# A change to a kernel

A Trainium2 kernel in raw Bass. Each change is traced through the code before it is run; then its result is given, and at the end why.

## The inputs

From the reference program:

~~~python
D_MODEL = 1024
BATCH = 1
SEQ = 512
DEPTH = 2
N_META = 16
N_A_LAYERS = DEPTH // 2
N_B_LAYERS = DEPTH - N_A_LAYERS
NORM_EPS = 1e-6
GDN_QK_HEADS = 8
GDN_V_HEADS = 16
GDN_DK = 128
GDN_DV = 128
GDN_CONV = 4
GDN_CHUNK = 64
GDN_QK_W = GDN_QK_HEADS * GDN_DK
GDN_V_W = GDN_V_HEADS * GDN_DV
GDN_CONV_W = 2 * GDN_QK_W + GDN_V_W
GDN_IN_W = GDN_CONV_W + GDN_V_W + 2 * GDN_V_HEADS
MLA_HEADS = 16
MLA_NOPE = 128
MLA_ROPE = 64
MLA_V = 128
MLA_Q_RANK = 256
MLA_KV_RANK = 128
MLA_QK = MLA_NOPE + MLA_ROPE
MLA_V_W = MLA_HEADS * MLA_V
MLA_IN_W = MLA_Q_RANK + MLA_V_W
ROPE_THETA = 10000.0
Q_BLOCK = 128
DEPTH_2 = 1
CTX_LEN = 256
GRID_W = 64
EPS = 1e-6
MIX_WIDTH = D_MODEL
GLA_WIDTH = MIX_WIDTH // 2
DIFF_WIDTH = MIX_WIDTH - GLA_WIDTH
GLA_HEADS = 4
GLA_DV = GLA_WIDTH // GLA_HEADS
GLA_DK = GLA_DV // 2
GLA_QK = GLA_HEADS * GLA_DK
GLA_GATE_RANK = 16
GLA_GATE_NORM = 16.0
GLA_CHUNK = 64
DIFF_HEADS = 4
DIFF_DV = DIFF_WIDTH // DIFF_HEADS
DIFF_DH = DIFF_DV // 2
def setup_inputs(seed=0):
    out = dict(first_inputs(seed))
    for name, value in second_inputs(seed + 1).items():
        if name != "x":
            out[name + "_2"] = value
    return out
def setup_inputs(seed=0):
    import zlib
    import numpy as np
    out = dict(_drawn_inputs(seed))
    spreads = {}
    factors = {'post_norm': 2.68,
     'gdn_out_norm': 2.867,
     'kv_norm': 4.585,
     'kv_latent_norm': 3.91,
     'mla_q_latent_norm': 8.0,
     'ctx_2': 2.813,
     'b_mod_2': 7.285,
     'norm1_g_2': 8.0,
     'gla_gate_up_2': 3.482,
     'gla_gate_bias_2': 8.0,
     'gla_norm_g_2': 8.0,
     'diff_q_norm_g_2': 8.0,
     'diff_k_norm_g_2': 8.0,
     'diff_lambda_q_2': 64.0,
     'diff_lambda_k_2': 8.0,
     'diff_norm_g_2': 64.0,
     'norm2_g_2': 8.0}
    for name, (base, spread) in spreads.items():
        noise = np.random.default_rng([zlib.crc32(name.encode()), seed]).standard_normal(out[name].shape)
        drawn = base * np.exp(spread * noise) if base else spread * noise
        out[name] = __import__('jax').numpy.asarray(drawn.astype(out[name].dtype))
    for name, factor in factors.items():
        out[name] = (out[name] * factor).astype(out[name].dtype)
    return out
~~~

## The kernel

This version passes the check below. Parts that the changes do not touch are left out, as marked.

~~~python
from contextlib import ExitStack
import concourse.bass as bass
import numpy as np
from concourse import mybir
F32 = mybir.dt.float32
ALU = mybir.AluOpType
ACT = mybir.ActivationFunctionType
AX = mybir.AxisListType
P = 128
D = 1024
KD = D // P
SEQ = 512
N_META = 16
# ... lines 14 to 30 left out
FFN = 2816
KF = FFN // P
# ... lines 33 to 35 left out
SLOT = 2048
# ... lines 37 to 86 left out
MASK_W = (2 * GLA_LV + 1) * 32
# ... lines 88 to 117 left out
REUSED = {
# ... lines 119 to 123 left out
    "lam_s": ("vk_d", 40), "dnx": ("st_d", 40), "drope": ("sqo_d", 0), "dmx": ("sq_d", 8), "da": ("gincl_d", 8),
    "osq": ("dmin_d", 40), "oss_d": ("qk_d", 8), "dmerge": ("nprep", 8), "gabs": ("attn_d", 8),
 "gde": ("invP", 48), "kdd_d": ("invT", 96), "snap_d": ("conv", 32),
    "mo0": ("go0", 32), "mo1": ("go1", 32), "mo2": ("go2", 32), "mo3": ("go3", 32), "mout": ("gout", 8),
# ... lines 128 to 134 stand in the diff
    def __init__(self, eng, sem):
        self.eng, self.sem, self.base, self.n = eng, sem, 0, 0
    def link(self, ins):
# ... lines 138 to 144 left out
def two_blocks(nc, t):
    ctx = ExitStack()
    with ctx:
# ... lines 148 to 153 left out
        hn_all = sb("hn_all", KD * TOK2)
        big = sb("big", KF * SEQ)
        ring = sb("ring", 4 * SLOT)
# ... lines 157 to 160 left out
        scr = sb("scr", SCR_N)
        PS = ctx.enter_context(nc.psum_tensor("PS", [P, 8, 512], F32))
# ... lines 163 to 165 left out
        ident = const("ident")
        ones = const("ones")
        hT = res[:, :].rearrange("p (k n) -> p k n", k=KD)
        hn = hn_all[:, 0:KD * L].rearrange("p (k n) -> p k n", k=KD)
# ... lines 170 to 172 left out
        yq = hn_all[:, 0:KD * SEQ].rearrange("p (k n) -> p k n", k=KD)
        slot = [ring[:, s * SLOT:(s + 1) * SLOT] for s in range(4)]
# ... lines 175 to 196 left out
        rstd0 = scr[:, 12 * D:12 * D + L]
# ... lines 198 to 251 left out
        def beside(i, l, part):
# ... lines 253 to 256 left out
            own = lambda name: [(name, i, 0, 1)]
# ... lines 258 to 314 left out
        def up(name, n):
            return s[name], n + REUSED.get(name, (None, 0))[1] + (name in CREDITED)
# ... lines 317 to 322 left out
        def wslot(k, n, kt=KD):
            return slot[k][:, 0:kt * n].rearrange("p (k n) -> p k n", k=kt)
        act_link = dve_link = None
        block = ctx.enter_context(nc.Block())
        def gemm_out_sp(sp, n, w, free_a, free_b):
# ... lines 328 to 330 left out
            for k in range(4):
                sp.dma_start(wslot(k, P, 16), wv[:, :, k * P:(k + 1) * P]).then_inc(s[n + "o%d" % k], 16)
            for k in range(4):
                sp.wait_ge(*up(n + "out", k + 1))
                sp.dma_start(wslot(k, P, 16), wv[:, :, (4 + k) * P:(5 + k) * P]).then_inc(s[n + "o%d" % k], 16)
# ... lines 336 to 366 left out
        def gemm_out_act(act, n, y, shape, bank, beside=None):
            for m in range(KD):
                b = 2 * (m % 2)
                act.wait_ge(*up(n + "out", m + 1))
                nc.scalar.activation(shape(y[:, m, :]), bank(b), ACT.Copy).then_inc(s[n + "out_ev"], 1)
# ... lines 372 to 379 left out
        def gemm_out_dve(dve, n, gain, y, h, width):
# ... lines 381 to 397 left out
            for m in range(KD):
# ... lines 399 to 401 left out
                nc.vector.tensor_tensor(h[:, m, :], h[:, m, :], gtmp[:, m, 0:width], ALU.add).then_inc(s[n + "res"], 1)
        hx = hT[:, :, N_META:L]
# ... lines 404 to 466 left out
        def mla_sp(sp):
# ... lines 468 to 486 left out
            for p in range(2, PAIRS):
                sp.wait_ge(*up("pj", last_piece(2 * p - 3)))
# ... lines 489 to 492 left out
            for k in range(8):
                if k % 2 == 0 and k < 4:
                    sp.wait_ge(*up("pj", last_piece(13) if k == 0 else len(PIECES)))
                if k >= 4:
                    sp.wait_ge(*up("mout", k - 3))
                sp.dma_start(wslot(k % 4, P, 16), wv[:, :, k * P:(k + 1) * P]).then_inc(s["mo%d" % (k % 4)], 16)
        def mla_pe(pe):
# ... lines 500 to 527 left out
            def piece(h, kind, part=None):
# ... lines 529 to 532 left out
                if n > 1 and part != 1:
                    pe.wait_ge(*up("pev", n - 1))
# ... lines 535 to 556 left out
                ins.then_inc(s["pj"], 1)
# ... lines 558 to 571 left out
            def score(n, q):
                j = n % 2
                if q == 0:
                    pe.wait_ge(*up("ex", order_no(n, 2)))
                elif n > 0:
                    pe.wait_ge(*up("ex", order_no(n - 1, 0 if q == 2 else q)))
# ... lines 578 to 581 left out
                ins.then_inc(s["sc"], 1)
            def turn(n, q):
                pe.wait_ge(*up("pn", order_no(n, q)))
                b = 4 if q % 2 else 5
                if 4 * n + (TILES - 1 - q) >= 2:
                    pe.wait_ge(*up("pt", order_no(n, q) - 2))
                for k in range(q + 1):
                    ins = nc.tensor.transpose(PS[:, b, k * P:(k + 1) * P], pr_b[q][:, N_META + k * P:N_META + (k + 1) * P],
                                              ident)
                for m, at in {3: (), 2: ((2, 384),), 1: ((3, 256), (1, 384)), 0: ((0, 128),)}[q]:
                    ins = nc.tensor.transpose(PS[0:N_META, b, at:at + P], pr_b[m][:, 0:N_META], ident)
                ins.then_inc(s["tr"], 1)
# ... lines 594 to 598 left out
            def early(m, a, b):
                if a == 0:
                    pe.wait_ge(*up("mo%d" % m, 16))
                    if m == 0:
                        pe.wait_ge(*up("pev", len(PIECES)))
                    else:
                        pe.wait_ge(*up("ex", order_no(15, 0)))
                out_rows(m, range(a, b))
            for n in range(MLA_HEADS):
                nxt = n + 1 < MLA_HEADS
                pe.wait_ge(*up("pev", last_piece(n)))
# ... lines 610 to 641 left out
                pe.wait_ge(*up("pt", 4 * n + 4))
# ... lines 643 to 672 left out
        def mla_act(act):
# ... lines 674 to 683 left out
            A(two(lat0), halves(0), ACT.Copy).then_inc(s["lat"], 1)
            A(two(latsq0), halves(0), ACT.Square).then_inc(s["latsq"], 1)
            for k in range(2):
                act.wait_ge(*up("md_mm", 3 + k))
                A(latq[:, k, :], PS[:, 4 + k, :], ACT.Copy).then_inc(s["lat"], 1)
                A(latsqq[:, k, :], PS[:, 4 + k, :], ACT.Square).then_inc(s["latsq"], 1)
            act.wait_ge(*up("krf", 1))
            A(two(krr), halves(2), ACT.Copy).then_inc(s["krr"], 1)
            act.wait_ge(*up("lms", 1))
            A(two(latr0), halves(0), ACT.Ln, bias=eps).then_inc(s["lrl"], 1)
            A(latrq, PS[:, 4, :], ACT.Ln, bias=eps).then_inc(s["lrl"], 1)
            act.wait_ge(*up("lrl", 1))
            A(latr0, latr0, ACT.Exp, scale=-0.5).then_inc(s["lrs"], 1)
            act.wait_ge(*up("lrl", 2))
            A(latrq, latrq, ACT.Exp, scale=-0.5).then_inc(s["lrs"], 1)
            def piece(h, kind):
                p, j = divmod(h, 2)
                act.wait_ge(*up("pj", piece_no(h, kind)))
# ... lines 702 to 715 left out
                ins.then_inc(s["pev"], 1)
            def soft(n, q):
                k = 4 * (n % 2) + q
                act.wait_ge(*up("mx", order_no(n, q)))
                if n > 0:
                    act.wait_ge(*up("tr", 4 * (n - 1) + (4, 3, 2, 3)[q]))
                A(pr_b[q], scores(q), ACT.Exp, bias=nms[:, k:k + 1], scale=MLA_SCALE, accum_out=psum_[:, k:k + 1])\
                    .then_inc(s["ex"], 1)
            def turned(n, q):
                act.wait_ge(*up("tr", order_no(n, q)))
# ... lines 726 to 732 left out
                ins.then_inc(s["pt"], 1)
# ... lines 734 to 766 left out
        def mla_dve(dve):
# ... lines 768 to 789 left out
            def rotate(h):
                dve.wait_ge(*up("pj", piece_no(h, "qr")))
                V.tensor_tensor(qr_b[h % 2], PS[:, 7, :], rope[:, N_META:L], ALU.mult).then_inc(s["pev"], 1)
            def maximum(n, q):
                k = 4 * (n % 2) + q
                dve.wait_ge(*up("sc", order_no(n, q)))
# ... lines 796 to 798 left out
                V.tensor_scalar(nms[:, k:k + 1], nm[:, k:k + 1], -MLA_SCALE, None, ALU.mult).then_inc(s["mx"], 1)
            def normalise(n, q):
                k = 4 * (n % 2) + q
                dve.wait_ge(*up("ex", order_no(n, q)))
                link(V.reciprocal(prec[:, k:k + 1], psum_[:, k:k + 1]))
                V.tensor_scalar(pr_b[q], pr_b[q], prec[:, k:k + 1], None, ALU.mult).then_inc(s["pn"], 1)
# ... lines 805 to 826 left out
        modb = mod[:, :].rearrange("p (t c) -> p t c", c=2)
# ... lines 828 to 831 left out
        MSH1, MSC1, MG1, MSH2, MSC2, MG2 = (KD * k for k in range(6))
# ... lines 833 to 836 left out
        T2 = scr[:, 11264:11264 + TAB2_W - MASK_W]
        acos, asin, starts = T2[:, 0:SEQ], T2[:, SEQ:2 * SEQ], T2[:, 2 * SEQ:2 * SEQ + TOK2]
# ... lines 839 to 865 left out
        Elv = [big[:, 4096 + k * D:4096 + (k + 1) * D] for k in range(2)]
# ... lines 867 to 874 left out
        hid = big[:, :].rearrange("p (k n) -> p k n", k=KF)
        sgb = [scr[:, 12288 + k * SEQ:12288 + (k + 1) * SEQ] for k in range(4)]
        xm2 = hn_all[:, 0:KD * SEQ].rearrange("p (k n) -> p k n", k=KD)
# ... lines 878 to 885 stand in the diff
                    (2848, 256, "dv"), (1024, 256, "gr"), (1280, 256, "gr")]
        IN_TILES = []
        seen = {}
# ... lines 889 to 979 left out
        def b2_sp(sp):
            sp.wait_ge(*up("mout", KD))
            sp.wait_ge(*up("mres", KD))
            def in_slot(n):
                at, w, _ = IN_SLOTS[n]
                sp.dma_start(wslot(n % 4, w), w2v[:, :, at:at + w]).then_inc(s["ii%d" % (n % 4)], 16)
# ... lines 986 to 995 left out
            sp.dma_start(T2, t["tables2"][:, MASK_W:TAB2_W]).then_inc(s["tab2_in"], 16)
            sp.dma_start(masks, t["tables2"][:, 0:MASK_W]).then_inc(s["tab2_in"], 16)
            for n in range(4, len(IN_SLOTS)):
                sp.wait_ge(*up("ti", last_tile[n - 4] + 1))
                in_slot(n)
            wo = t["w_out_2"][0].rearrange("(k p) n -> p k n", p=P)
# ... lines 1002 to 1040 stand in the diff
            for k in range(KD):
                pe.wait_ge(*up("sq2_d", k + 2))
                ins = mm(PS[:, 0, :], const("mean_d"), sq2[:, k, CTX:TOK2], start=(k == 0), stop=(k == KD - 1))
            ins.then_inc(s["ms2"], 1)
            def tile(n, ka, kb):
                sl, kind, m, _ = IN_TILES[n]
                w = wslot(sl % 4, IN_SLOTS[sl][1])
# ... lines 1048 to 1196 left out
            def turn(u):
                pe.wait_ge(*up("da", u + 1))
                if u >= 1:
                    pe.wait_ge(*up("dat", u))
                    pe.wait_ge(*up("doe", u))
                for b in range(6):
                    ins = nc.tensor.transpose(scores128(6)[:, b * P:(b + 1) * P], E_b[u % 2][0][:, b * P:(b + 1) * P], ident)
                ins.then_inc(s["dtr"], 1)
# ... lines 1205 to 1218 left out
            def rows_out(m, ks):
                sl = m // 2
                for k in ks:
                    ins = mm(PS[:, MBANK[m % 4], :], wslot(sl % 2, 256)[:, k, (m % 2) * P:(m % 2 + 1) * P], mix[:, k, :],
                             start=(k == 0), stop=(k == KD - 1))
                if ks[-1] == KD - 1:
                    ins.then_inc(s["wo_mm"], 1)
# ... lines 1226 to 1232 left out
            part = {"tile": tile, "lam": lam, "glog": glog, "diag": diag, "lv_b": lv_b, "ktr": ktr, "gds": gds, "out": out,
                    "gms": gms, "ms": ms, "perm": perm, "score": score, "turn": turn, "value": value,
                    "merge_a": merge_a, "mixed": mixed}
            for x in ORDER:
                part.get(x[0], skip)(*x[1:])
# ... lines 1238 to 1242 left out
                pe.wait_ge(*up("x1_d", m - 3))
                rows_out(m, range(KD))
            for k in range(KD):
# ... lines 1246 to 1283 stand in the diff
            A = nc.scalar.activation
            chain = Chain(act, s["act_chain3"])
            link = chain.link
            for k in range(KD):
                act.wait_ge(*up("mres", k + 1))
                A(sq2[:, k, CTX:TOK2], hx[:, k, :], ACT.Square).then_inc(s["sq2_d"], 1)
# ... lines 1290 to 1293 left out
            for k in range(KD):
                for c in range(2):
                    act.wait_ge(*up("mt_d", 2 * k + c + 1))
                    x = slice(CTX, TOK2) if c == 0 else slice(0, CTX)
                    A(xm[:, k, x], mtmp[:, k, x], ACT.Identity, bias=modb[:, MSH1 + k, c:c + 1]).then_inc(s["xm_d"], 1)
            act.wait_ge(*up("lam_s", 1))
            A(lame, lame, ACT.Exp).then_inc(s["lam_e"], 1)
            def tile(n, ka, kb):
# ... lines 1302 to 1306 left out
                if kind == "dv":
                    if n == DV0:
                        act.wait_ge(*up("gds", 10))
                    ins = A(dv[:, m, idx * 256:(idx + 1) * 256], PS[:, b, 0:256], ACT.Copy)
                elif kind == "gv":
                    ins = A(gv[:, m, idx * 256:(idx + 1) * 256], PS[:, b, 0:256], ACT.Copy)
                elif kind == "gq":
                    ins = A(gq[:, idx, :], PS[:, b, :], ACT.Copy, scale=0.125)
                elif kind == "gr":
                    if n == GR0:
                        act.wait_ge(*up("gfin", 1))
                    ins = A(gr[:, idx, :], PS[:, b, :], ACT.Copy)
                elif kind == "dq":
                    ins = A(dq[:, idx, :], PS[:, b, :], ACT.Copy)
                else:
                    o = down if kind == "down" else (gk if kind == "gk" else dk)[:, idx, :]
                    ins = A(two(o), PS[:, b:b + 2, 0:TOK2 // 2], ACT.Copy)
# ... lines 1324 to 1338 left out
            def ktr(z, part):
                b = pair_bank("ktr", 2 * z + part)
                act.wait_ge(*up("gktr", 2 * z + part + 1))
                act.wait_ge(*up(*(("gds", 5) if z == 1 else ("gscan", 4))))
                A(knat2[:, 6 * part:6 * part + 6, :].rearrange("p (b u) n -> p b (u n)", b=2), PS[:, b:b + 2, 0:3 * P],
                  ACT.Copy).then_inc(s["knat2_d"], 1)
# ... lines 1345 to 1371 left out
            def sq(j):
                if j == 2:
                    act.wait_ge(*up("dnx", 4))
                if j == 3:
                    act.wait_ge(*up("gfin", 1))
# ... lines 1377 to 1401 left out
            def turn(u):
                act.wait_ge(*up("dtr", u + 1))
                if u >= 2:
                    act.wait_ge(*up("dpv", u - 1))
                A(aT_b[u % 2], scores128(6)[:, 0:TOK2], ACT.Copy).then_inc(s["dat"], 1)
            def value(u):
                h, q = divmod(u, 4)
                act.wait_ge(*up("dpv", u + 1))
                A(mix[:, 4 + h, q * P:(q + 1) * P], PS[:, 7, 256:384], ACT.Copy).then_inc(s["doe"], 1)
            def gated():
                act.wait_ge(*up("te", NT_IN))
                A(gr, gr, ACT.Silu).then_inc(s["gsil"], 1)
# ... lines 1414 to 1417 left out
            part = {"tile": tile, "glog": glog, "sig_a": sig_a, "kd_a": kd_a, "ktr": ktr, "lv_a": lv_a, "lv_c": lv_c,
                    "out": out, "gms": gms, "sq": sq, "ln": ln, "soft": soft, "turn": turn, "value": value, "gated": gated,
                    "merge_b": merge_b}
            for x in ORDER:
                part.get(x[0], skip)(*x[1:])
            for k in range(KD):
                act.wait_ge(*up("x1_d", k + 1))
                A(sq3[:, k, :], hx[:, k, :], ACT.Square).then_inc(s["sq3_d"], 1)
            act.wait_ge(*up("ms3", 1))
            link(A(rs3, PS[:, 6, :], ACT.Ln, bias=eps))
            A(rs3, rs3, ACT.Exp, scale=-0.5).then_inc(s["rs3_d"], 1)
# ... lines 1429 to 1444 stand in the diff
            link = chain.link
            TT = V.tensor_tensor
            dve.wait_ge(*up("side_ev", SIDES))
            link(TT(modb, modb, cols("bmod").rearrange("p (t o) -> p t o", o=1).broadcast_to([P, 48, 2]), ALU.add))
            link(V.tensor_scalar(A1, modb[:, MSC1:MSC1 + KD, :], 1.0, None, ALU.add))
            link(V.tensor_scalar(A2, modb[:, MSC2:MSC2 + KD, 0], 1.0, None, ALU.add))
            TT(A1, A1, cols("n1g").rearrange("p (t o) -> p t o", o=1).broadcast_to([P, KD, 2]), ALU.mult)
            TT(A2, A2, cols("n2g"), ALU.mult)
# ... lines 1453 to 1456 left out
            for k in range(KD):
                for c in range(2):
                    x = slice(CTX, TOK2) if c == 0 else slice(0, CTX)
                    src = hx[:, k, :] if c == 0 else ctxT[:, k, :]
# ... lines 1461 to 1463 left out
            link(TT(lamp, lamq, lamk, ALU.mult))
            V.tensor_reduce(lame, lamp, AX.X, ALU.add).then_inc(s["lam_s"], 1)
            def lam():
                dve.wait_ge(*up("lam_mm", 1))
                V.tensor_scalar(nlam, PS[:, pair_bank("lam", 0), 0:1], 0.2, -1.0, ALU.add, ALU.mult).then_inc(s["lam_d"], 1)
            def sig_a(z):
                dve.wait_ge(*up("glog_e", 2 * z + 2))
                link(V.tensor_scalar(Yt[:, z], Y[:, z], -1.0, None, ALU.mult))
                TT(Yt[:, z], Yt[:, z], Y[:, z], ALU.min).then_inc(s["gabs"], 1)
            def sig_b(z):
                dve.wait_ge(*up("gln", z + 1))
                dve.wait_ge(*up("tab2_in", 32))
                link(V.scalar_tensor_tensor(out=Y[:, z], in0=Y[:, z], scalar=0.0, in1=Yt[:, z], op0=ALU.min, op1=ALU.subtract))
                link(V.tensor_scalar(Y[:, z], Y[:, z], 1.0 / 16, None, ALU.mult))
                step = 1 if z == 0 else -1
                for k in range(2):
                    V.tensor_tensor_scan(cum[:, z, k, ::step], starts, Y[:, z, k, ::step], 0.0, ALU.mult, ALU.add)\
                        .then_inc(s["gscan"], 1)
            def kd_a(z):
# ... lines 1483 to 1487 left out
                TT(kdd.rearrange("p k (c n) -> p k c n", n=P), cz[:, :, :, e:e + 1].broadcast_to([P, 2, 6, P]), cz,
                   ALU.subtract).then_inc(s["gde"], 1)
            def kd_b(z):
                dve.wait_ge(*up("gdx", 3 * z + 1))
                TT(kdd, kdd, gk, ALU.mult).then_inc(s["kdd_d"], 1)
                dve.wait_ge(*up("gdx", 3 * z + 3))
                TT(qdec[:, z], qdec[:, z], gq, ALU.mult).then_inc(s["gde"], 1)
# ... lines 1495 to 1499 left out
            def lv_a(n):
# ... lines 1501 to 1508 left out
                TT(E[:, :, :, ki, :], ref, cx[:, :, :, ki, :], ALU.subtract).then_inc(s["gexp_in"], 1)
            def lv_b(n):
# ... lines 1511 to 1513 left out
                TT(E[:, :, :, ki, :], E[:, :, :, ki, :], v(gk[:, :, CTX:TOK2])[:, :, :, ki, :], ALU.mult).then_inc(s["gqk"], 1)
# ... lines 1515 to 1553 left out
            def gms():
                og_ = oG.rearrange("p k n -> p (k n)")
                dve.wait_ge(*up("gla_r", 1))
                V.scalar_tensor_tensor(out=og_, in0=og_, scalar=col("glan"), in1=gsq2, op0=ALU.mult, op1=ALU.mult)\
                    .then_inc(s["gfin"], 1)
            def gated():
                og_ = oG.rearrange("p k n -> p (k n)")
                dve.wait_ge(*up("gsil", 1))
                dve.wait_ge(*up("gfin", 1))
                TT(og_, og_, gr.rearrange("p k n -> p (k n)"), ALU.mult).then_inc(s["mix_d"], 1)
# ... lines 1564 to 1569 left out
            def perm(j):
                for n in (2 * j, 2 * j + 1):
# ... lines 1572 to 1578 left out
                    TT(xs, xs, rtmp, ALU.add).then_inc(s["drope"], 1)
# ... lines 1580 to 1586 left out
            def mixture(u):
# ... lines 1588 to 1593 left out
                link(TT(rr[:, 1:2], rr[:, 1:2], nlam, ALU.mult))
                link(V.tensor_scalar(E_b[u % 2][0], E_b[u % 2][0], rr[:, 0:1], None, ALU.mult))
                V.scalar_tensor_tensor(out=E_b[u % 2][0], in0=E_b[u % 2][1], scalar=rr[:, 1:2], in1=E_b[u % 2][0],
                                       op0=ALU.mult, op1=ALU.add).then_inc(s["da"], 1)
# ... lines 1598 to 1608 left out
            def merge_c(h):
# ... lines 1610 to 1613 left out
                link(TT(osq, osq, keep, ALU.mult))
# ... lines 1615 to 1617 left out
            part = {"lam": lam, "sig_a": sig_a, "sig_b": sig_b, "kd_a": kd_a, "kd_b": kd_b, "lv_a": lv_a, "lv_b": lv_b,
                    "diag": diag, "lv_c": lv_c, "blocks": blocks, "gds": gds, "gms": gms, "gated": gated, "nx": nx, "perm": perm,
                    "soft": soft, "mixture": mixture, "merge_a": merge_a, "merge_b": merge_b, "merge_c": merge_c}
            for x in ORDER:
                part.get(x[0], skip)(*x[1:])
            for m in range(KD):
# ... lines 1624 to 1647 stand in the diff
            sp.dma_start(CT[:, :], t["tables"]).then_inc(s["const_in"], 16)
            sp.dma_start(rows_a, t["gdn_conv_w"][0].rearrange("j (t p) -> (j t) p", p=P)).then_inc(s["vec_in"], 16)
            vec = (("pre0", t["pre_norm"][0:1]), ("pre1", t["pre_norm"][1:2]), ("post0", t["post_norm"][0:1]),
                   ("post1", t["post_norm"][1:2]), ("kvn", t["kv_norm"].rearrange("(o n) -> o n", o=1)),
# ... lines 1652 to 1669 left out
            def qk_weights(i):
                w = wslot(0, 256)
                sp.dma_start(w[:, :, 0:P], w_gdn[:, :, i * P:(i + 1) * P]).then_inc(s["s0"], 16)
                sp.dma_start(w[:, :, P:2 * P], w_gdn[:, :, D + i * P:D + (i + 1) * P]).then_inc(s["s0"], 16)
            def v_weights(i):
                sp.dma_start(wslot(1, 256), w_gdn[:, :, 2 * D + i * 256:2 * D + (i + 1) * 256]).then_inc(s["s1"], 16)
            def z_weights(i):
                sp.dma_start(wslot(2, 256), w_gdn[:, :, GDN_Z + i * 256:GDN_Z + (i + 1) * 256]).then_inc(s["s2"], 16)
            def mod_weights(i, j):
                at = i * 768 + j * 256
                sp.dma_start(wslot(3, 256), w_mod[:, :, at:at + 256]).then_inc(s["wm_in"], 16)
# ... lines 1681 to 1687 left out
            sp.dma_start(spill, res[:, :]).then_inc(s["h_out"], 16)
# ... lines 1689 to 1711 left out
            sp.wait_ge(*up("h_out", 16))
# ... lines 1713 to 1717 left out
        def _(pe):
# ... lines 1719 to 1724 left out
            nc.tensor.transpose(PS[:, 0, P:2 * P], rows_b, ident).then_inc(s["vec_tr"], 1)
# ... lines 1726 to 1744 left out
            pe.wait_ge(*up("hn0", 1))
# ... lines 1746 to 1981 left out
        def _(act):
# ... lines 1983 to 1988 left out
            A(vecs[:, 0:2 * P + 4], PS[:, 0, 0:2 * P + 4], ACT.Copy).then_inc(s["vec_ev"], 1)
# ... lines 1990 to 1992 left out
            for n in range(4):
                b = 2 + 2 * (n % 2)
                act.wait_ge(*up("x_tr", n + 2))
                A(hT[:, :, N_META + n * P:N_META + (n + 1) * P],
                  PS[:, b:b + 2, :].rearrange("p b (k n) -> p (b k) n", n=P), ACT.Copy).then_inc(s["x_ev"], 1)
# ... lines 1998 to 2001 left out
            for n, name in enumerate(("c", "cctx")):
                act.wait_ge(*up("csil_z", 1))
                A(csil[:, n::32], cols(name), ACT.Silu).then_inc(s["c_act"], 1)
            act.wait_ge(*up("ms0", 1))
            act_link(A(two(rstd0), halves(6), ACT.Ln, bias=eps))
            A(rstd0, rstd0, ACT.Exp, scale=-0.5).then_inc(s["rstd0"], 1)
# ... lines 2008 to 2018 left out
            A(GV[:, 0:96], PS[0:C, 0, 0:96], ACT.Copy).then_inc(s["act_g"], 1)
# ... lines 2020 to 2027 left out
            def raw(name, n):
# ... lines 2029 to 2036 left out
                A(pre[c % 2][:, 3 + b * HALF:3 + (b + 1) * HALF], src, ACT.Copy).then_inc(s["side_ev"], 1)
            def silu(c, n):
                act.wait_ge(*up("conv", n * 4 + c + 1))
                A(act6[:, c, :], acc[c % 2], ACT.Silu).then_inc(s["silu"], 1)
# ... lines 2041 to 2045 left out
            def zgate(name, n):
# ... lines 2047 to 2050 left out
                A(act6[:, 4 + int(name[1]), b * HALF:(b + 1) * HALF], src, ACT.Silu).then_inc(s["side_ev"], 1)
# ... lines 2052 to 2067 left out
            def natural(name, n):
# ... lines 2069 to 2071 left out
                A(o, PS[0:C, side_bank(name, n), 0:HC * P], ACT.Copy).then_inc(s["side_ev"], 1)
# ... lines 2073 to 2079 left out
            def mod_row(name, n):
                ready(name, n)
                j = int(name[1])
                A(modrow[:, 256 * j:256 * j + 256], PS[:, side_bank(name, n), 0:256], ACT.Copy).then_inc(s["side_ev"], 1)
            def mod_cols(n):
                ready("mt", n)
                A(mod[:, n * 12:n * 12 + 12], PS[:, side_bank("mt", n), 0:12], ACT.Copy).then_inc(s["side_ev"], 1)
# ... lines 2087 to 2139 left out
            def scan(i):
                n = i + 1
                if n < QK_HEADS:
                    norm_log(0, n)
                    if i == 0:
                        act.wait_ge(*up("h_out", 16))
# ... lines 2146 to 2197 left out
        def _(dve):
# ... lines 2199 to 2206 left out
            dve.wait_ge(*up("rstd0", 1))
# ... lines 2208 to 2210 left out
            ins.then_inc(s["hn0"], 1)
# ... lines 2212 to 2228 left out
            V.tensor_tensor(gx[5], PS[0:C, 1, 0:96], GV[:, 0:96], ALU.subtract).then_inc(s["dve_g"], 1)
# ... lines 2230 to 2284 left out
            def start_inverse(n):
# ... lines 2286 to 2295 left out
                V.tensor_tensor(c12(TUc[:, 0]), ident32, c12(Pc), ALU.subtract).then_inc(s["invT"], 1)
# ... lines 2297 to 2461 left out
~~~

## The check

Each version is built for the chip and then run in the instruction-level simulator with its race detector on. The run must end, and the outputs must be finite and agree with the reference within bounds. A version can fail by a data race, a semaphore race, a deadlock, NaN or inf, wrong values, a read of memory that it has not written, or a refusal by the build. The simulator fills memory that was never written with NaN and refuses most reads of bytes that still belong to an earlier tile.

## Change 1, to the kernel above

~~~diff
--- before.py
+++ after.py
@@ -128,7 +128,8 @@
     "mout_ev": ("gout_ev", 8), "mo_sq": ("go_sq", 8), "mo_acc": ("go_acc", 8), "mo_ms": ("go_ms", 1),
     "mo_rstd": ("go_rstd", 1), "gla_o": ("sq0_done", 8), "gla_sq": ("x_ev", 5), "gla_ms": ("x_tr", 5),
     "gla_r": ("ms0", 1), "gcopy": ("rev", 16), "gla_l": ("rr", 16), "lam_d": ("csil_z", 1),
-    "gsil": ("h_out", 16), "gfin": ("hn0", 1), "lrl": ("rstd0", 1), "mo_t": ("go_t", 8),
+    "gsil": ("h_out", 16), "gfin": ("hn0", 1), "fs_d": ("mx", 64), "fp_d": ("pn", 64), "fv_d": ("pt", 64), "ft_d": ("tr", 64),
+    "op_d": ("sc", 64), "ov_d": ("ex", 64), "os_d": ("pj", 104), "ot_d": ("pev", 104), "lrl": ("rstd0", 1), "mo_t": ("go_t", 8),
 }
 CREDITED = ("og_d", "hid_d", "xo_d", "xo_tr", "ob_d", "out_st")
 class Chain:
@@ -878,8 +879,34 @@
         sq3 = scr[:, 0:4096].rearrange("p (k n) -> p k n", k=KD)
         mt3 = scr[:, 4096:8192].rearrange("p (k n) -> p k n", k=KD)
         rs3 = scr[:, 8192:8192 + SEQ]
-        xo = [scr[:, 9216 + k * SEQ:9216 + (k + 1) * SEQ] for k in range(2)]
-        ob = [scr[:, 10240 + k * SEQ:10240 + (k + 1) * SEQ] for k in range(2)]
+        QTR = SEQ // 2
+        f_T = [xm2[:, 0:4, QTR:SEQ]] + [scr[:, 3584 + k * D:3584 + (k + 1) * D].rearrange("p (k n) -> p k n", k=4)
+                                        for k in range(3)]
+        f_S = [[scr[:, 8704 - b * 2048 + k * 512:8704 - b * 2048 + (k + 1) * 512].rearrange("p (k n) -> p k n", k=4)
+                for k in range(4)] for b in range(2)]
+        f_slot = [hn_all[:, 4096:6144].rearrange("p (k n) -> p k n", k=KD), wslot(3, 256)]
+        f_buf = [scr[:, b * 1792:(b + 1) * 1792] for b in range(2)]
+        f_p1, f_v, f_w = ([x[:, k * QTR:(k + 1) * QTR] for x in f_buf] for k in range(3))
+        f_g, f_up = ([x[:, k * QTR:(k + 2) * QTR] for x in f_buf] for k in (3, 5))
+        def f_w_of(u):
+            w = f_slot[u % 2]
+            return w[:, 0:4, 0:P], w[:, 4:8, 0:P], w[:, 0:4, P:2 * P], w[:, 4:8, P:2 * P]
+        def f_x(k, n):
+            return xm2[:, 4 * k:4 * k + 4, n * QTR:(n + 1) * QTR]
+        def f_bank(u, q, n=QTR):
+            return PS[:, 4 * (u % 2) + q, 0:n]
+        KH = KF // 2
+        KO = KH * P
+        o_W = [x.rearrange("p (k n) -> p k n", k=KF) for x in (ring[:, 0:4 * KO], scr[:, 0:4 * KO])]
+        o_S = [hn_all[:, k * KO:(k + 1) * KO].rearrange("p (k n) -> p k n", k=KH) for k in range(4)]
+        o_T = [hid[:, 0:KH, QTR:SEQ]] + [scr[:, 10752 + k * 2 * KO:10752 + (k + 1) * 2 * KO].rearrange("p (k n) -> p k n", k=KH)
+                                         for k in range(3)]
+        o_p1, o_v, o_w = (scr[:, 5632 + k * QTR:5632 + (k + 1) * QTR] for k in range(3))
+        xo = [[scr[:, 6400 + (2 * b + k) * SEQ:6400 + (2 * b + k + 1) * SEQ] for k in range(2)] for b in range(2)]
+        ob = [[scr[:, 8448 + (2 * b + k) * SEQ:8448 + (2 * b + k + 1) * SEQ] for k in range(2)] for b in range(2)]
+        def o_w_of(u):
+            w = o_W[u % 2]
+            return w[:, 0:KH, 0:P], w[:, KH:KF, 0:P], w[:, 0:KH, P:2 * P], w[:, KH:KF, P:2 * P]
         w2v = t["w_in_2"][0].rearrange("(k p) n -> p k n", p=P)
         IN_SLOTS = [(1536, 32, "down"), (256, 256, "gk"), (0, 256, "gq"), (512, 256, "gv"), (768, 256, "gv"),
                     (1568, 256, "dq"), (1824, 256, "dq"), (2080, 256, "dk"), (2336, 256, "dk"), (2592, 256, "dv"),
@@ -1002,39 +1029,39 @@
             sp.wait_ge(*up("ti", NT_IN))
             for n in range(2):
                 sp.dma_start(wslot(n, 256), wo[:, :, 256 * n:256 * n + 256]).then_inc(s["wo_in%d" % n], 16)
+            wf = t["w_ffn_in_2"][0].rearrange("(k p) n -> p k n", p=P)
+            def ffn_slot(m, j):
+                for g in range(2):
+                    sp.dma_start(f_slot[j][:, :, g * P:(g + 1) * P],
+                                 wf[:, :, m * P + g * FFN:(m + 1) * P + g * FFN]).then_inc(s["fi%d" % j], 16)
+            for j in range(2):
+                ffn_slot(j, j)
             for n in range(2):
                 sp.wait_ge(*up("wo_mm", 2 * n + 2))
                 sp.dma_start(wslot(n, 256), wo[:, :, 256 * (n + 2):256 * (n + 3)]).then_inc(s["wo_in%d" % n], 16)
-            wf = t["w_ffn_in_2"][0].rearrange("(k p) n -> p k n", p=P)
-            def ffn_slot(m, j):
-                for g in range(2):
-                    sp.dma_start(wslot(2 + j, 256)[:, :, g * P:(g + 1) * P],
-                                 wf[:, :, bass.ds(m * P + g * FFN, P)]).then_inc(s["fi%d" % j], 16)
-            for j in range(2):
-                ffn_slot(j, j)
-            with sp.Fori(0, KF // 2 - 1) as i:
+            wq_ = t["w_ffn_out_2"][0].rearrange("(k p) n -> p k n", p=P)
+            def out_slot(u):
+                sp.dma_start(o_W[u % 2], wq_[:, :, 2 * u * P:2 * (u + 1) * P]).then_inc(s["fo%d" % (u % 2)], 16)
+            for u in range(2, KF):
+                sp.wait_ge(*up("fi_mm", 7 * u - 7))
+                ffn_slot(u, u % 2)
+                if u == 4:
+                    sp.wait_ge(*up("wo_mm", 8))
+                    out_slot(0)
+            sp.wait_ge(*up("hid_d", KF))
+            out_slot(1)
+            ov = t["out"][0].rearrange("(t p) d -> p t d", p=P)
+            def store(m):
+                sp.wait_ge(*up("ob_d", m + 1))
+                sp.dma_start(ov[:, :, m * P:(m + 1) * P], ob[m // 2 % 2][m % 2].rearrange("p (t n) -> p t n", t=4))\
+                    .then_inc(s["out_st"], 16)
+            for u in range(2):
+                sp.wait_ge(*up("fo_mm", 7 * u + 7))
+                out_slot(u + 2)
                 for j in range(2):
-                    sp.wait_ge(*up("fi_mm", i * 4 + 2 * j + 2))
-                    ffn_slot(i * 2 + 2 + j, j)
-            wq_ = t["w_ffn_out_2"][0].rearrange("(k p) n -> p k n", p=P)
-            def out_slot(m, j):
-                w = ring[:, 2 * SLOT * j:2 * SLOT * j + KF * P].rearrange("p (k n) -> p k n", k=KF)
-                sp.dma_start(w, wq_[:, :, bass.ds(m * P, P)]).then_inc(s["fo%d" % j], 16)
-            sp.wait_ge(*up("wo_mm", 8))
-            out_slot(0, 0)
-            sp.wait_ge(*up("fi_mm", 2 * KF))
-            out_slot(1, 1)
-            ov = t["out"][0].rearrange("(t p) d -> p t d", p=P)
-            def store(m, j):
-                sp.wait_ge(*up("ob_d", m + 1))
-                sp.dma_start(ov[:, :, bass.ds(m * P, P)], ob[j].rearrange("p (t n) -> p t n", t=4)).then_inc(s["out_st"], 16)
-            with sp.Fori(0, KD // 2 - 1) as i:
-                for j in range(2):
-                    sp.wait_ge(*up("fo_mm", i * 2 + j + 1))
-                    out_slot(i * 2 + 2 + j, j)
-                    store(i * 2 + j, j)
-            for j in range(2):
-                store(KD - 2 + j, j)
+                    store(2 * u + j)
+            for m in range(4, KD):
+                store(m)
             sp.wait_ge(*up("out_st", 16 * KD))
         def b2_pe(pe):
             mm = nc.tensor.matmul
@@ -1246,38 +1273,80 @@
                 pe.wait_ge(*up("sq3_d", k + 1))
                 ins = mm(PS[:, 6, :], const("mean_d"), sq3[:, k, :], start=(k == 0), stop=(k == KD - 1))
             ins.then_inc(s["ms3"], 1)
-            def ffn(i, j):
-                pe.wait_ge(*up("fi%d" % j, i * 32 + 32))
-                pe.wait_ge(*up("hid_d", i * 2))
-                for g in range(2):
-                    for k in range(KD):
-                        if j == 0 and g == 0:
+            def ffn(u):
+                G1, G2, U1, U2 = f_w_of(u)
+                S1, S2, S3, S4 = f_S[u % 2]
+                T1, T2, T3, T4 = f_T
+                def product(q, a, b):
+                    for k in range(4):
+                        if u == 0 and a is G1:
                             pe.wait_ge(*up("xm2_d", k + 1))
-                        ins = mm(PS[:, 2 * j + g, :], wslot(2 + j, 256)[:, k, g * P:(g + 1) * P], xm2[:, k, :],
-                                 start=(k == 0), stop=(k == KD - 1))
+                        ins = mm(f_bank(u, q), a[:, k, :], b[:, k, :], start=(k == 0), stop=(k == 3))
                     ins.then_inc(s["fi_mm"], 1)
-            with pe.Fori(0, KF // 2) as i:
-                ffn(i, 0)
-                ffn(i, 1)
-            pe.wait_ge(*up("hid_d", KF))
-            def ffn_out(i, j):
-                pe.wait_ge(*up("fo%d" % j, i * 16 + 16))
-                pe.wait_ge(*up("xo_d", i * 2))
-                w = ring[:, 2 * SLOT * j:2 * SLOT * j + KF * P].rearrange("p (k n) -> p k n", k=KF)
-                for k in range(KF):
-                    ins = mm(PS[:, j, :], w[:, k, :], hid[:, k, :], start=(k == 0), stop=(k == KF - 1))
+                pe.wait_ge(*up("fi%d" % (u % 2), 32 * (u // 2 + 1)))
+                if u >= 2:
+                    pe.wait_ge(*up("fv_d", 7 * u - 7))
+                product(0, G1, f_x(0, 0))
+                if u == 0:
+                    pe.wait_ge(*up("ft_d", 3))
+                pe.wait_ge(*up("fs_d", 4 * u + 3))
+                product(1, S2, T2)
+                product(2, S1, T1)
+                if u == 0:
+                    pe.wait_ge(*up("ft_d", 4))
+                pe.wait_ge(*up("fs_d", 4 * u + 4))
+                product(3, S3, T3)
+                pe.wait_ge(*up("fp_d", u + 1))
+                product(0, G2, f_x(1, 0))
+                pe.wait_ge(*up("fv_d", 7 * u + 1))
+                product(1, S4, f_x(1, 1))
+                pe.wait_ge(*up("fv_d", 7 * u + 2))
+                product(2, U2, T4)
+            for u in range(KF):
+                ffn(u)
+            def out_product(u, q, a, b):
+                for k in range(KH):
+                    ins = mm(PS[:, q, 0:QTR], a[:, k, :], b[:, k, :], start=(k == 0), stop=(k == KH - 1))
                 ins.then_inc(s["fo_mm"], 1)
-            def turn(i, j):
-                pe.wait_ge(*up("xo_d", i * 2 + j + 1))
-                pe.wait_ge(*up("ob_d", i * 2))
+            def turn(m):
+                pe.wait_ge(*up("xo_d", m + 1))
+                if m >= 4:
+                    pe.wait_ge(*up("ob_d", m - 3))
                 for q in range(4):
-                    ins = nc.tensor.transpose(PS[:, 4 + j, q * P:(q + 1) * P], xo[j][:, q * P:(q + 1) * P], ident)
+                    ins = nc.tensor.transpose(PS[:, 4 + m % 4, q * P:(q + 1) * P], xo[m // 2 % 2][m % 2][:, q * P:(q + 1) * P],
+                                              ident)
                 ins.then_inc(s["xo_tr"], 1)
-            with pe.Fori(0, KD // 2) as i:
-                ffn_out(i, 0)
-                ffn_out(i, 1)
-                turn(i, 0)
-                turn(i, 1)
+            pe.wait_ge(*up("hid_d", KF - 1))
+            for u in range(KD // 2):
+                A11, A12, A21, A22 = o_w_of(u)
+                S1, S2, S3, S4 = o_S
+                T1, T2, T3, T4 = o_T
+                pe.wait_ge(*up("fo%d" % (u % 2), 16 * (u // 2 + 1)))
+                if u > 0:
+                    pe.wait_ge(*up("ov_d", 7 * u - 2))
+                out_product(u, 0, A11, hid[:, 0:KH, 0:QTR])
+                if u > 0:
+                    pe.wait_ge(*up("ov_d", 7 * u - 1))
+                else:
+                    pe.wait_ge(*up("hid_d", KF))
+                out_product(u, 1, A12, hid[:, KH:KF, 0:QTR])
+                if u > 0:
+                    turn(2 * u - 2)
+                    turn(2 * u - 1)
+                    pe.wait_ge(*up("ov_d", 7 * u))
+                pe.wait_ge(*up("ot_d", 4 * KH))
+                pe.wait_ge(*up("os_d", 4 * u + 3))
+                out_product(u, 2, S2, T2)
+                out_product(u, 3, S1, T1)
+                pe.wait_ge(*up("op_d", u + 1))
+                out_product(u, 0, S3, T3)
+                pe.wait_ge(*up("os_d", 4 * u + 4))
+                pe.wait_ge(*up("ov_d", 7 * u + 1))
+                out_product(u, 1, S4, hid[:, KH:KF, QTR:SEQ])
+                pe.wait_ge(*up("ov_d", 7 * u + 2))
+                out_product(u, 2, A22, T4)
+            turn(KD - 2)
+            turn(KD - 1)
         def scores128(b):
             return PS[:, b:b + 2, :].rearrange("p b n -> p (b n)")
         def b2_act(act):
@@ -1429,16 +1498,24 @@
             for k in range(KD):
                 act.wait_ge(*up("mt3_d", k + 1))
                 A(xm2[:, k, :], mt3[:, k, :], ACT.Identity, bias=modb[:, MSH2 + k, 0:1]).then_inc(s["xm2_d"], 1)
-            with act.Fori(0, KF // 2) as i:
-                for j in range(2):
-                    act.wait_ge(*up("fi_mm", i * 4 + 2 * j + 1))
-                    act.wait_ge(*up("hid_d", i * 2))
-                    A(sgb[j], PS[:, 2 * j, :], ACT.Silu).then_inc(s["sg_d"], 1)
-            with act.Fori(0, KD // 2) as i:
-                for j in range(2):
-                    act.wait_ge(*up("xo_tr", i * 2 + j + 1))
-                    act.wait_ge(*up("out_st", i * 32))
-                    A(ob[j], PS[:, 4 + j, :], ACT.Copy).then_inc(s["ob_d"], 1)
+            for u in range(KF):
+                b = u % 2
+                act.wait_ge(*up("fi_mm", 7 * u + 1))
+                if u >= 2:
+                    act.wait_ge(*up("hid_d", u - 1))
+                A(f_p1[b], f_bank(u, 0), ACT.Copy).then_inc(s["fp_d"], 1)
+                act.wait_ge(*up("fv_d", 7 * u + 6))
+                A(f_g[b], f_g[b], ACT.Silu).then_inc(s["sg_d"], 1)
+            for u in range(KD // 2):
+                act.wait_ge(*up("fo_mm", 7 * u + 1))
+                if u > 0:
+                    act.wait_ge(*up("ov_d", 7 * u - 5))
+                A(o_p1, PS[:, 0, 0:QTR], ACT.Copy).then_inc(s["op_d"], 1)
+                for m in ([2 * u - 2, 2 * u - 1] if u > 0 else []) + ([6, 7] if u == 3 else []):
+                    act.wait_ge(*up("xo_tr", m + 1))
+                    if m >= 4:
+                        act.wait_ge(*up("out_st", 16 * (m - 3)))
+                    A(ob[m // 2 % 2][m % 2], PS[:, 4 + m % 4, :], ACT.Copy).then_inc(s["ob_d"], 1)
         def b2_dve(dve):
             V = nc.vector
             chain = Chain(dve, s["dve_chain3"])
@@ -1624,24 +1701,107 @@
                 dve.wait_ge(*up("wo_mm", m + 1))
                 V.scalar_tensor_tensor(out=hx[:, m, :], in0=PS[:, MBANK[m % 4], :], scalar=modb[:, MG1 + m, 0:1],
                                        in1=hx[:, m, :], op0=ALU.mult, op1=ALU.add).then_inc(s["x1_d"], 1)
+            def weight_sums(u):
+                G1, G2, U1, U2 = f_w_of(u)
+                S1, S2, S3, S4 = f_S[u % 2]
+                dve.wait_ge(*up("fi%d" % (u % 2), 32 * (u // 2 + 1)))
+                TT(S1, U1, U2, ALU.add).then_inc(s["fs_d"], 1)
+                TT(S3, G1, U1, ALU.subtract)
+                dve.wait_ge(*up("fs_d", 4 * u + 1))
+                TT(S2, S1, G1, ALU.subtract).then_inc(s["fs_d"], 2)
+                dve.wait_ge(*up("fs_d", 4 * u + 3))
+                TT(S4, G2, S2, ALU.subtract).then_inc(s["fs_d"], 1)
+            weight_sums(0)
             dve.wait_ge(*up("rs3_d", 1))
             for k in range(KD):
                 V.scalar_tensor_tensor(out=mt3[:, k, :], in0=hx[:, k, :], scalar=A2[:, k:k + 1], in1=rs3, op0=ALU.mult,
                                        op1=ALU.mult).then_inc(s["mt3_d"], 1)
-            with dve.Fori(0, KF // 2) as i:
-                for j in range(2):
-                    dve.wait_ge(*up("sg_d", i * 2 + j + 1))
-                    dve.wait_ge(*up("fi_mm", i * 4 + 2 * j + 2))
-                    TT(hid[:, bass.ds(i * 2 + j, 1), :], sgb[j].rearrange("p (o n) -> p o n", o=1),
-                       PS[:, 2 * j + 1:2 * j + 2, :], ALU.mult).then_inc(s["hid_d"], 1)
-            with dve.Fori(0, KD // 2) as i:
-                for j in range(2):
-                    dve.wait_ge(*up("fo_mm", i * 2 + j + 1))
-                    dve.wait_ge(*up("xo_tr", i * 2))
-                    V.scalar_tensor_tensor(out=xo[j].rearrange("p (o n) -> p o n", o=1), in0=PS[:, j:j + 1, :],
-                                           scalar=modb[:, bass.ds(i * 2 + (MG2 + j), 1), 0:1],
-                                           in1=hx[:, bass.ds(i * 2 + j, 1), :], op0=ALU.mult, op1=ALU.add)\
-                        .then_inc(s["xo_d"], 1)
+            dve.wait_ge(*up("xm2_d", KD))
+            T1, T2, T3, T4 = f_T
+            TT(T3, f_x(1, 1), T1, ALU.subtract).then_inc(s["ft_d"], 1)
+            dve.wait_ge(*up("ft_d", 1))
+            TT(T1, T1, f_x(0, 0), ALU.subtract).then_inc(s["ft_d"], 1)
+            dve.wait_ge(*up("ft_d", 2))
+            TT(T2, f_x(1, 1), T1, ALU.subtract).then_inc(s["ft_d"], 1)
+            dve.wait_ge(*up("ft_d", 3))
+            TT(T4, f_x(1, 0), T2, ALU.subtract).then_inc(s["ft_d"], 1)
+            for u in range(KF):
+                b = u % 2
+                dve.wait_ge(*up("fp_d", u + 1))
+                dve.wait_ge(*up("fi_mm", 7 * u + 2))
+                TT(f_v[b], f_bank(u, 1), f_p1[b], ALU.add).then_inc(s["fv_d"], 1)
+                dve.wait_ge(*up("fi_mm", 7 * u + 3))
+                dve.wait_ge(*up("fv_d", 7 * u + 1))
+                TT(f_w[b], f_bank(u, 2), f_v[b], ALU.add).then_inc(s["fv_d"], 1)
+                dve.wait_ge(*up("fi_mm", 7 * u + 4))
+                dve.wait_ge(*up("fv_d", 7 * u + 2))
+                TT(f_up[b][:, QTR:SEQ], f_bank(u, 3), f_w[b], ALU.add).then_inc(s["fv_d"], 1)
+                TT(f_v[b], f_bank(u, 3), f_v[b], ALU.add).then_inc(s["fv_d"], 1)
+                if u + 1 < KF:
+                    weight_sums(u + 1)
+                dve.wait_ge(*up("fi_mm", 7 * u + 5))
+                TT(f_g[b][:, 0:QTR], f_bank(u, 0), f_p1[b], ALU.add).then_inc(s["fv_d"], 1)
+                dve.wait_ge(*up("fi_mm", 7 * u + 6))
+                TT(f_g[b][:, QTR:SEQ], f_bank(u, 1), f_w[b], ALU.add).then_inc(s["fv_d"], 1)
+                dve.wait_ge(*up("fi_mm", 7 * u + 7))
+                dve.wait_ge(*up("fv_d", 7 * u + 4))
+                TT(f_up[b][:, 0:QTR], f_bank(u, 2), f_v[b], ALU.add).then_inc(s["fv_d"], 1)
+                dve.wait_ge(*up("fv_d", 7 * u + 7))
+                dve.wait_ge(*up("sg_d", u + 1))
+                TT(hid[:, u, :], f_g[b], f_up[b], ALU.mult).then_inc(s["hid_d"], 1)
+                if u >= KH:
+                    k, n = u - KH, 4 * (u - KH)
+                    T1, T2, T3, T4 = (x[:, k, :] for x in o_T)
+                    h0, h1 = hid[:, u, 0:QTR], hid[:, u, QTR:SEQ]
+                    dve.wait_ge(*up("hid_d", u + 1))
+                    TT(T3, h1, T1, ALU.subtract).then_inc(s["ot_d"], 1)
+                    dve.wait_ge(*up("ot_d", n + 1))
+                    TT(T1, T1, hid[:, k, 0:QTR], ALU.subtract).then_inc(s["ot_d"], 1)
+                    dve.wait_ge(*up("ot_d", n + 2))
+                    TT(T2, h1, T1, ALU.subtract).then_inc(s["ot_d"], 1)
+                    dve.wait_ge(*up("ot_d", n + 3))
+                    TT(T4, h0, T2, ALU.subtract).then_inc(s["ot_d"], 1)
+            def out_sums(u, part):
+                A11, A12, A21, A22 = o_w_of(u)
+                S1, S2, S3, S4 = o_S
+                if part == 0:
+                    dve.wait_ge(*up("fo%d" % (u % 2), 16 * (u // 2 + 1)))
+                    TT(S1, A21, A22, ALU.add).then_inc(s["os_d"], 1)
+                    dve.wait_ge(*up("os_d", 4 * u + 1))
+                    TT(S2, S1, A11, ALU.subtract).then_inc(s["os_d"], 1)
+                    TT(S3, A11, A21, ALU.subtract).then_inc(s["os_d"], 1)
+                else:
+                    dve.wait_ge(*up("os_d", 4 * u + 2))
+                    TT(S4, A12, S2, ALU.subtract).then_inc(s["os_d"], 1)
+            out_sums(0, 0)
+            out_sums(0, 1)
+            for u in range(KD // 2):
+                x0, x1 = xo[u % 2]
+                def sum_(o, q, x, product, own=None):
+                    dve.wait_ge(*up("fo_mm", 7 * u + product))
+                    if own:
+                        dve.wait_ge(*up("ov_d", 7 * u + own))
+                    TT(o, PS[:, q, 0:QTR], x, ALU.add).then_inc(s["ov_d"], 1)
+                def finish(m, x, own):
+                    dve.wait_ge(*up("ov_d", 7 * u + own))
+                    V.scalar_tensor_tensor(out=x, in0=x, scalar=modb[:, MG2 + m, 0:1], in1=hx[:, m, :], op0=ALU.mult,
+                                           op1=ALU.add).then_inc(s["xo_d"], 1)
+                dve.wait_ge(*up("op_d", u + 1))
+                if u >= 2:
+                    dve.wait_ge(*up("xo_tr", 2 * u - 2))
+                sum_(x0[:, 0:QTR], 1, o_p1, 2)
+                sum_(o_v, 2, o_p1, 3)
+                sum_(o_w, 3, o_v, 4, 2)
+                sum_(x1[:, QTR:SEQ], 0, o_w, 5, 3)
+                sum_(o_v, 0, o_v, 5)
+                if u + 1 < KD // 2:
+                    out_sums(u + 1, 0)
+                sum_(x0[:, QTR:SEQ], 1, o_w, 6)
+                finish(2 * u, x0, 6)
+                if u + 1 < KD // 2:
+                    out_sums(u + 1, 1)
+                sum_(x1[:, 0:QTR], 2, o_v, 7, 5)
+                finish(2 * u + 1, x1, 7)
         @block.sync
         def _(sp):
             credit(sp, ["out_st"])
~~~

### Trace

1. The hunks, in order.
 - REUSED: eight aliases, `fs_d`/mx, `fp_d`/pn, `fv_d`/pt, `ft_d`/tr, `op_d`/sc, `ov_d`/ex (64 each), `os_d`/pj and `ot_d`/pev (104 each).
 - Layout: FFN views in `hn_all`, `scr` and ring slot 3. Output views in `ring`, `scr`, `hn_all`, `hid`. `xo` and `ob` become 2x2 buffers.
 - SP: unrolled loads on `fi0/1` and `fo0/1`; stores on `out_st`.
 - PE: seven products per step on `fi_mm` and `fo_mm`, with new bank use, and `turn(m)` in banks 4 to 7.
 - ACT: `f_p1`, in-place Silu, `o_p1`, and `ob` copies behind `out_st`.
 - DVE: weight sums, token sums, recombination, `hid`, `xo`.

2. Algebra of the FFN. With A11=G1, A12=G2, A21=U1, A22=U2, the sums are S1=A21+A22, S2=S1-A11, S3=A11-A21, S4=A12-S2. The token sums are T3=B22-B12, T1=B12-B11, T2=B22-T1, T4=B21-T2, a negated Winograd T4. DVE forms `f_v`=P6+P1, `f_w`=P5+`f_v`, and the high half of `f_up` as P7+`f_w`. Then `f_v` gains P7, gate low is P2+P1, gate high is P3+`f_w`, and up low is `f_v`+P4, where the plus sign suits the negated T4. The values are right. The output half uses the same identities with KH=11, and row blocks 2u and 2u+1 match the weight columns.

3. FFN banks. u=0 uses 0 to 3, u=1 uses 4 to 7. Bank 0 is rewritten after `fp_d` u+1, bank 1 after `fv_d` 7u+1, bank 2 after 7u+2. At u=2 PE waits `fv_d` 7, which covers all seven DVE reads of u=0; at u=21 it waits 140. Bank 6 held `ms3`, and `rs3_d` precedes `mt3` and `xm2_d`, for which PE waits. No conflict.

4. FFN loads. `ffn_slot(u, u % 2)` follows `fi_mm` 7u-7: 7 at u=2, 140 at u=21, which ends step u-2. Those products waited for `fs_d`, so DVE has read the slot too. Each slot gets 32 per load, and PE waits 32, 64, ..., 352. The first loads follow `ti` NT_IN, when ring slot 3 is idle. Other tenants of `hn_all[:, 4096:6144]` stand in left-out lines.

5. Is S3 published? `TT(S3, G1, U1, ALU.subtract)` has no increment; the next instruction, S2, adds 2. The counts per step are 1+2+1=4, so 4u+3 and 4u+4 agree. S3 precedes S2 on DVE, whose queue is strict FIFO, and the DRAIN holds the next op until the pipe empties. PE uses S3 only after `fs_d` 4u+4, so S4 has completed as well. The Trainium skill says compute semaphores increment by 1; whether the builder refuses 2 is not shown. This leaves a small risk.

6. FFN buffers in `scr`. `f_buf` is 0 to 3584, `f_T` 3584 to 6656, `f_S[1]` 6656 to 8704, `f_S[0]` 8704 to 10752. `weight_sums(0)` runs before `rs3` (8192 to 8704) is read and does not touch it. `f_T` is written after `xm2_d` KD, so ACT has read `mt3`. `f_S[1]` comes after that. At u, DVE rewrites `f_S[(u+1)%2]` after `fi_mm` 7u+4, past step u-1. `f_p1` is rewritten after `hid_d` u-1, and Silu waits `fv_d` 7u+6. Closed.

7. Output buffers. `o_W[0]` is `ring` 0 to 5632, below slot 3 at 6144, loaded after `wo_mm` 8. `o_W[1]` is `scr` 0 to 5632, loaded after `hid_d` KF. `o_p1`, `o_v`, `o_w` end at 6400, `xo` at 8448, `ob` at 10496; `o_T` covers 10752 to 19200. SCR_N is left out. `o_S` covers `hn_all` 0 to 5632, after the last FFN product.

8. Output banks. P1 of step u waits `ov_d` 7u-2 (bank 0 reads are the fourth and fifth sums). Bank 1 waits 7u-1, bank 2 waits 7u, and bank 3's only read is earlier. `o_p1` waits 7u-5, the second sum of u-1. `out_sums(u+1, 0)` follows `fo_mm` 7u+5 and part 1 follows 7u+6, so S1 to S4 are free. `xo` waits `xo_tr` 2u-2. `turn(4)` waits `ob_d` 1. All hold.

9. Deadlock? SP at u=0 waits `fo_mm` 7, loads weights 2, then stores 0 and 1. Those need `ob_d` 2, hence turns 0 and 1 inside PE's u=1, which needs only `fo1` 16. SP at u=1 waits `fo_mm` 14, loads weights 3, then stores 2 and 3. PE u=3 gets `fo1` 32. ACT at u=3 copies 4 to 7, and SP stores from 4 on. No cycle.

10. The store semaphore. Each store ends `.then_inc(s["out_st"], 16)` on one semaphore. ACT has
 `if m >= 4: act.wait_ge(*up("out_st", 16 * (m - 3)))`
 and then writes `ob[m // 2 % 2][m % 2]`. For m=4 the target is `ob[0][0]`, read by store 0, and the wait is 16 plus the credit of 1. Is store 0 the only possible source of those 16?
 ACT has by then made copies 0 to 3, so `ob_d` admits stores 0 to 3. SP issues 0, 1, 2, 3 with waits only on `ob_d` and `fo_mm`, none on an earlier store. By these waits all four may be in flight.

11. What 17 proves. The Trainium skill's DMA page says completion is not FIFO per issuing engine, that engines post separate increments, and that with two DMAs in flight on one semaphore a wait for the earlier one's count can pass before it has landed. By the count alone, 16 can be met by parts of stores 0 and 1. At m=5 the 32 can come from stores 0 to 3, and at m=6 the 48 from 0 to 4. At m=7 the 64 has 0 to 5 behind it.
 Does another edge order store 0 before ACT's copy 4? PE's `turn(4)` waits `ob_d`, not `out_st`, and `out_slot` waits `fo_mm`. Neither of these waits does.

12. Against the earlier code: ACT waited `out_st` `i * 32` before copies 2i and 2i+1. At copy 2i exactly 2i stores could have been issued, so the wait demanded every outstanding store. Copy 2i+1 repeated an already met value. The new wait asks for a proper part of what is outstanding. Weight slots keep one semaphore each (`fi0/1`, `fo0/1`), so they do not share this trait. SP's final `16 * KD` asks for everything.

13. Weighing. The algebra, banks, loads and dependencies close on quoted waits. The increment of 2 and the size of `scr` are unseen build limits. The certain finding is the `out_st` wait at m=4, whose count, taken alone, different DMA increments can satisfy. In real timing store 0 probably ended long before, so values would come out right. The forecast is a semaphore race on `out_st`.

Verdict before the run: it fails with a semaphore race (chance of passing: 33 in 100).

### Result

The version failed with a semaphore race.

~~~text
SemaphoreRace: Activation (I-14527) waits for semaphore $246 out_st >= 49, which can be met by SP (I-416) (incremented it to 49) and also by SP (I-422) (incremented it to 97): on hardware the wait may pass after either.
~~~

## Trying a fix

Steps 10 and 11 found it. With the credit of 1, 49 is ACT's wait of 48 at m=6. I-416 is store 2 (1+48) and I-422 is store 5 (1+96), issued while store 2 may still be unfinished. The repair orders the stores by pairs.

~~~diff
--- before.py
+++ after.py
@@ -1053,4 +1053,6 @@
             ov = t["out"][0].rearrange("(t p) d -> p t d", p=P)
             def store(m):
+                if m >= 2 and m % 2 == 0:
+                    sp.wait_ge(*up("out_st", 16 * m))
                 sp.wait_ge(*up("ob_d", m + 1))
                 sp.dma_start(ov[:, :, m * P:(m + 1) * P], ob[m // 2 % 2][m % 2].rearrange("p (t n) -> p t n", t=4))\
@@ -1515,5 +1517,5 @@
                     act.wait_ge(*up("xo_tr", m + 1))
                     if m >= 4:
-                        act.wait_ge(*up("out_st", 16 * (m - 3)))
+                        act.wait_ge(*up("out_st", 32 * (m // 2 - 1)))
                     A(ob[m // 2 % 2][m % 2], PS[:, 4 + m % 4, :], ACT.Copy).then_inc(s["ob_d"], 1)
         def b2_dve(dve):
~~~

SP now completes each pair before issuing the next, and ACT waits for 33 or 65, whole pairs including the credit. Later increments are ordered after those counted, and each `ob` buffer's old store is included. Stores 0 to 3 need only copies 0 to 3, so no cycle appears. Four buffers remain. The main risk is a hidden fault in values or in the last stores, since the failing run stopped before its end. Chance of passing: 88 in 100.

The patched version passed the check.

The run confirms that ordering the stores by pairs satisfies the check; the patched version was not run on a chip. The patch cures the fault and keeps all four `ob` buffers. It gives up overlap between pairs, so at most two stores are in flight, and neither hunk was tested alone. "Stores 0 to 3 need only copies 0 to 3" is too narrow: `fo_mm` waits stand before them, and stores 2 and 3 now also need stores 0 and 1.

## Why change 1 failed

The rule is on the Trainium skill's DMA page: completion is not FIFO per issuing engine, and DMAs in flight on one semaphore can fill each other's counts. A later increment is harmless if it is ordered after the wait or after the increments that the wait counted. The starting kernel shared the semaphore safely, because its wait at each even copy asked for every store then issuable. By that page a chip could be harmed too, a copy replacing bytes that its buffer's earlier store has yet to read (not run).

The trace in hindsight. The forecast was right. Steps 10 and 11 decided it: one semaphore, stores unordered, a partial count.

Step 11 miscounts. As a list of the stores that may be issued by then, "At m=5 the 32 can come from stores 0 to 3" should be 0 to 4; "at m=6 the 48 from 0 to 4" should be 0 to 5; "the 64 has 0 to 5 behind it" should be 0 to 6. Step 13 puts the certain finding "at m=4"; the message names the wait at m=6 and does not say why 17 and 33 went unreported.

Step 5's "the DRAIN holds the next op until the pipe empties" overlooks the Vector page: an op not held starts earlier, and DRAIN is no visibility fence.

The patched version keeps the increment of 2 and the `scr` layout, so the check accepts both. Steps 4 and 7 met left-out lines.

To carry over. When buffers are multiplied so that more DMAs can be in flight, compare each wait on their shared semaphore with the increments of all DMAs that may be issued by then; a wait for fewer than all identifies the earlier ones if the other increments are ordered after the wait or after those it counts, as the patch's waits on SP make them.
